# A change to a kernel

A Trainium2 kernel in raw Bass. Each change is traced through the code before it is run; then its result is given, and at the end why.

## The inputs

From the reference program:

~~~python
D_MODEL = 1024
BATCH = 1
SEQ = 512
DEPTH = 1
DEC_BATCH = 8
DEC_SEQ = 4
PAST_LEN = 1024
PAGE_SIZE = 128
MIX_WIDTH = D_MODEL
N_HEADS = 8
HEAD_DIM = 64
N_KV_HEADS = 4
KV_GROUP = N_HEADS // N_KV_HEADS
ATT_WIDTH = N_HEADS * HEAD_DIM
KV_WIDTH = N_KV_HEADS * HEAD_DIM
MOBA_BLOCK = 256
MOBA_TOP_K = 3
Q_BLOCK = 32
GM_WIDTH = MIX_WIDTH - ATT_WIDTH
GM_GROUPS = 8
GM_GROUP_DIM = GM_WIDTH // GM_GROUPS
GM_CHUNK = 128
IN_COLS = ATT_WIDTH + 2 * KV_WIDTH + ATT_WIDTH + 3 * GM_WIDTH
NORM_EPS = 1e-6
LN_EPS = 1e-5
kernel_name = "hymba_moba_gmlp_decoder_step"
_drawn_inputs = setup_inputs
def setup_inputs(seed: int = 0) -> dict:
    key = jax.random.key(seed)
    ks = jax.random.split(key, 14)
    n_pages = PAST_LEN // PAGE_SIZE
    n_used = DEC_BATCH * n_pages
    n_phys = n_used + max(1, n_used // 4)
    nrm = jax.random.normal
    page_table = jax.random.permutation(ks[4], n_phys)[:n_used].reshape(DEC_BATCH, n_pages).astype(jnp.int32)
    return {
        "x_prompt": nrm(ks[0], (BATCH, SEQ, D_MODEL), jnp.float32),
        "x_sample": nrm(ks[1], (DEC_BATCH, DEC_SEQ, D_MODEL), jnp.float32),
        "cache_k": nrm(ks[2], (DEPTH, n_phys, PAGE_SIZE, N_KV_HEADS, HEAD_DIM), jnp.float32),
        "cache_v": nrm(ks[3], (DEPTH, n_phys, PAGE_SIZE, N_KV_HEADS, HEAD_DIM), jnp.float32),
        "page_table": page_table,
        "g_pre": 1.0 + 0.05 * nrm(ks[5], (DEPTH, D_MODEL), jnp.float32),
        "w_in": nrm(ks[6], (DEPTH, D_MODEL, IN_COLS), jnp.float32) * D_MODEL ** -0.5,
        "g_sgu": 1.0 + 0.05 * nrm(ks[7], (DEPTH, GM_WIDTH), jnp.float32),
        "w_spatial": nrm(ks[8], (DEPTH, GM_GROUPS, GM_CHUNK, GM_CHUNK), jnp.float32) * GM_CHUNK ** -0.5,
        "b_spatial": 1.0 + 0.1 * nrm(ks[9], (DEPTH, GM_GROUPS, GM_CHUNK), jnp.float32),
        "w_out": nrm(ks[10], (DEPTH, MIX_WIDTH, D_MODEL), jnp.float32) * MIX_WIDTH ** -0.5,
        "g_post": 1.0 + 0.05 * nrm(ks[11], (DEPTH, D_MODEL), jnp.float32),
    }
def setup_inputs(seed=0):
    import zlib
    import numpy as np
    out = dict(_drawn_inputs(seed))
    spreads = {}
    factors = {}
    for name, (base, spread) in spreads.items():
        noise = np.random.default_rng([zlib.crc32(name.encode()), seed]).standard_normal(out[name].shape)
        drawn = base * np.exp(spread * noise) if base else spread * noise
        out[name] = __import__('jax').numpy.asarray(drawn.astype(out[name].dtype))
    for name, factor in factors.items():
        out[name] = (out[name] * factor).astype(out[name].dtype)
    return out
~~~

## The kernel

This version passes the check below. Parts that the changes do not touch are left out, as marked.

~~~python
from contextlib import ExitStack
import concourse.bass as bass
from concourse import mybir
fp32 = mybir.dt.float32
f32r = mybir.dt.float32r
bf16 = mybir.dt.bfloat16
i32 = mybir.dt.int32
ALU = mybir.AluOpType
ACT = mybir.ActivationFunctionType
AX = mybir.AxisListType
P = 128
D = 1024
KD = D // P
SEQ, DEC_B, DEC_T = 512, 8, 4
SMP = DEC_B * DEC_T
TOK = SEQ + SMP
HALVES = [slice(0, SEQ // 2), slice(SEQ // 2, TOK)]
WIDE = TOK - SEQ // 2
MIX_COLS = [slice(0, SEQ // 2), slice(SEQ // 2, SEQ)]
HEADS, KVH, HD = 8, 4, 64
KVW = KVH * HD
PAGE, PAGES = 128, 8
BLOCK = 256
NBLK = PAGE * PAGES // BLOCK
GRP, GCH = 8, 64
NEG = -1.0e30
RMS_EPS, LN_EPS = 1e-6, 1e-5
QSCALE = HD ** -0.5
Q_T, K_T, V_T, GA_T, U_T, VS_T, GG_T = 0, 4, 6, 8, 12, 16, 20
ORDER = ([("q", j, Q_T + j) for j in range(4)] + [("k", j, K_T + j) for j in range(2)]
# ... lines 31 to 33 left out
NT = len(ORDER)
TILE_OF = {(kind, j): n for n, (kind, j, _) in enumerate(ORDER)}
OUT_CHUNKS = [(hf, kp) for hf in range(2) for kp in range(4)]
NW = NT + len(OUT_CHUNKS)
# ... lines 38 to 79 stand in the diff
        if h in [2 * TILE_OF["gg", gp] + 3 for gp in range(3)]:
            after(h, ("SP", (h - 3) // 2 - TILE_OF["gg", 0]))
        if u < len(UNITS):
            after(h, ("PSC", u), ("PN", u))
# ... lines 84 to 106 left out
T_OF, T_FREED_BY = {}, []
# ... lines 108 to 111 left out
    T_OF[_s] = len(T_FREED_BY)
    T_FREED_BY.extend(_by)
def freed(uses, n):
    return uses[n], sum(x == uses[n] for x in uses[:n + 1])
Z_FREED_BY = [{"q": "dve", "k": "dve", "v": "act", "vs": "act", "u": "act", "ga": "dve", "gg": "dve"}[kind]
              for kind, _, _ in ORDER for _ in range(2)]
HALF_BEFORE = {}
# ... lines 119 to 121 left out
    HALF_BEFORE[_s] = _h
# ... lines 123 to 125 left out
def lo_by(n):
    return "pool" if n < 2 or 13 <= n <= NT else "dve"
# ... lines 128 to 131 left out
def w_load_count(n):
    return sum(16 if 2 * m < NT else 32 for m in range(n // 2 % 2, n // 2 + 1, 2) if m)
def position(kind):
    return {s: n for n, s in enumerate(s for s in SCHEDULE if s[0] == kind)}
# ... lines 136 to 142 stand in the diff
    return slice(tt * P, tt * P + ROWS[tt])
def build(nc, x_prompt, x_sample, cache_k, cache_v, page_table, g_pre, w_in, g_sgu, w_spatial,
          b_spatial, w_out, g_post, y_prompt, y_sample, k_prompt, v_prompt, k_sample, v_sample,
          sgu_sample):
    n_phys = cache_k.shape[1]
# ... lines 148 to 155 left out
    with ExitStack() as ctx:
        def sem(name):
            return ctx.enter_context(nc.semaphore(name))
# ... lines 159 to 163 left out
        def place(name, shape, dt, at):
            return nc.alloc_sbuf_tensor_at(name, shape, dt, offset=at)
        R_H = region(2 * KD * TOK * 4)
        act_hi = place("act_hi", [P, KD, TOK], f32r, R_H)
        act_lo = place("act_lo", [P, KD, TOK], f32r, R_H + KD * TOK * 4)
# ... lines 169 to 179 stand in the diff
        w_hi = place("w_hi", [P, 2, D], f32r, R_W + 16384)
        w_lo = place("w_lo", [P, 2, D], f32r, R_W + 24576)
        R_Q = region(32768)
        x_sb = place("x_sb", [P, TT, D], fp32, R_Q)
        xn = place("xn", [P, 3, D], fp32, R_Q + 20480)
        q_st = place("q_st", [P, HEADS, SEQ], f32r, R_Q)
        k_hi = place("k_hi", [P, KVH, SEQ], f32r, R_Q + 16384)
        k_lo = place("k_lo", [P, KVH, SEQ], f32r, R_Q + 24576)
# ... lines 188 to 190 left out
        R_V = region(4096 + 8192 + 10240)
# ... lines 192 to 196 left out
        v_st = place("v_st", [P, 4, KVH, 2 * HD], f32r, R_V + 4096)
        vn = place("vn", [P, TT, 512], fp32, R_V + 12288)
        VW = KVW + 2
        R_P = 24576 + 4 * 4 * VW * 4
        R_D = region(R_P + 4096 + 4096)
        k_ring = place("k_ring", [P, 2, 4, KVW], fp32, R_D)
        x_sq = place("x_sq", [P, D], fp32, R_D + 8192)
# ... lines 204 to 212 stand in the diff
        probs = place("probs", [P, 2, 2, SEQ], fp32, R_D)
        pT_hi = place("pT_hi", [P, 2, 4, 2, P], f32r, R_D + 8192)
        pT_lo = place("pT_lo", [P, 2, 4, 2, P], f32r, R_D + 16384)
        y_sb = place("y_sb", [P, TT, D], fp32, R_D)
# ... lines 217 to 223 stand in the diff
            for d in shape[1:]:
                size *= d
            return place(name, shape, dt, region(-(-size * (2 if dt == bf16 else 4) // 32) * 32))
        ident = small("ident", [P, P])
# ... lines 228 to 235 left out
        R_O = region(2048)
        o_tmp = place("o_tmp", [HD, 2, 256], fp32, R_O)
# ... lines 238 to 251 left out
        q_s = small("q_s", [P, 4, SMP])
        att_s = q_s
        kv_s = small("kv_s", [SMP, 514])
        R_OD = region(1024)
        od = place("od", [P, KVW], fp32, R_OD)
        k_own = place("k_own", [SMP, 8, SMP], fp32, R_OD)
# ... lines 258 to 270 left out
        x_ss, x_sd, x_rs = stat[:, 0:5], stat[:, 5:10], stat[:, 10:15]
# ... lines 272 to 278 left out
        def psum(name, cols):
            return ctx.enter_context(nc.psum_tensor(name, [P, cols], fp32))
        Z = [psum("Z0", 512), psum("Z1", 512)]
# ... lines 282 to 288 stand in the diff
        x_in = [sem(f"x_in{t}") for t in range(TT)]
        xr_in = [sem(f"xr_in{t}") for t in range(TT)]
        gpre_in, wsp_in, b_in, gsgu_in, pages_in, gpost_in = (
            sem(n) for n in ("gpre_in", "wsp_in", "b_in", "gsgu_in", "pages_in", "gpost_in"))
        w_in_s = [sem("w_in0"), sem("w_in1")]
# ... lines 294 to 304 stand in the diff
        ug_done = sem("ug_done")
        x_std = sem("x_std")
        xn_done = sem("xn_done")
        xt_full = sem("xt_full")
        x_hi = sem("x_hi")
        x_split = sem("x_split")
# ... lines 311 to 313 left out
        z_free = {"act": sem("z_free_act"), "dve": sem("z_free_dve")}
        z_hi = sem("z_hi")
        t_full = sem("t_full")
# ... lines 317 to 323 stand in the diff
        dsc, down, own_taken = sem("dsc"), sem("down"), sem("own_taken")
        d_bias = sem("d_bias")
        d_exp = sem("d_exp")
        dpv = sem("dpv")
        od_done = sem("od_done")
# ... lines 329 to 335 left out
        o_hi = sem("o_hi")
        att_done = sem("att_done")
# ... lines 338 to 351 left out
            return k_ring[:, m % 2, :, :] if m % 4 < 2 else k_ring2[:, m % 2, :, :]
        def bank_free(eng, n):
# ... lines 354 to 363 stand in the diff
            return zga[:, k, cs] if k < KVH else zgg[:, k - KVH, cs]
        def mix_ready(eng, k, half):
            eng.wait_ge(z_full, 2 * NT - 1 + half)
            if k < KVH:
                eng.wait_ge(att_done, 4 * k + 2 + 2 * half)
# ... lines 369 to 391 left out
            return (w_hi if hi else w_lo)[:, n % 2, :]
        block = ctx.enter_context(nc.Block())
# ... lines 394 to 400 stand in the diff
                    for n in (2 * m - 4, 2 * m - 3):
                        sp.wait_ge(w_split[lo_by(n)], lo_count(n))
                    if 2 * (m - 2) >= NT:
                        sp.wait_ge(ys, m - 1 - NT // 2)
                if 2 * m < NT:
                    col = ORDER[2 * m][2] * P
                    dst, src = w_raw[:, m % 2, :].rearrange("p (k c) -> p k c", k=KD), w_in_v[:, :, col:col + 2 * P]
# ... lines 408 to 446 left out
            queue = []
            for m in range(2, NW // 2):
                queue.append((2 * (2 * m - 4) + 0.1 if 2 * m < NT + 6 else 2 * NT + 1, load_w, m))
            for m in range(4, 16):
# ... lines 451 to 457 stand in the diff
            queue.sort(key=lambda q: q[0])
            rest_at = HALF_BEFORE["PSC", 15] + 0.7
# ... lines 460 to 478 left out
        def _(pool):
            count = [0]
            def link(ins):
                count[0] += 1
                ins.then_inc(pool_step, 1)
                pool.wait_ge(pool_step, count[0])
# ... lines 485 to 491 left out
            pool.wait_ge(pool_step, 6)
            def select(t, pattern, op, fill, base, mult):
# ... lines 494 to 499 stand in the diff
            for c in range(KVH):
                for r in range(2):
                    m = own_mask[32 * c:32 * c + 32, r, :].rearrange("p (b t) -> p b t", t=DEC_T)
# ... lines 503 to 507 left out
            select(bd_mask[:, :, :], [[-4, DEC_B], [0, DEC_T]], ALU.is_ge, 0.0, 0, 1)
            select(bd_mask[:, :, :], [[4, DEC_B], [0, DEC_T]], ALU.is_ge, 0.0, 3, -1)
            for n in range(1, 4):
# ... lines 511 to 519 stand in the diff
                    .then_inc(w_split["pool"], 1)
            split_lo(0)
            split_lo(1)
            pool.wait_ge(xn_done, 2 * TT)
            nc.gpsimd.memset(v_ring[:, :, :, KVW:VW], 1.0).then_inc(ones_made, 1)
            pool.dma_start(wsp[:, :, :], w_spatial[0].rearrange("g t s -> t g s")).then_inc(wsp_in, 16)
            pool.wait_ge(wsp_in, 16)
            nc.gpsimd.affine_select(out=wsp[:, :, :], in_=wsp[:, :, :], pattern=[[0, GRP], [-1, P]],
                                    compare_op=ALU.is_ge, fill=0.0, base=0, channel_multiplier=1)\
# ... lines 529 to 549 stand in the diff
                    src = kvn[:, tt % 2, :] if tt < 4 else kv_s[:, :]
                    pool.wait_ge(t_free["act"], freed(T_FREED_BY, T_OF[s])[1])
                    landed = stored_kv[tt % 2] if tt < 4 else stored_kvs
                    pool.dma_start(kv_rows(k_prompt, k_sample, tt), src[:, 0:KVW]).then_inc(landed, 16)
                    pool.dma_start(kv_rows(v_prompt, v_sample, tt), src[:, KVW:2 * KVW]).then_inc(landed, 16)
# ... lines 555 to 564 left out
                elif kind == "LNM":
                    tt = s[1]
                    R = ROWS[tt]
# ... lines 568 to 581 left out
        def _(act):
            chain = [0]
            def link(ins):
                chain[0] += 1
                ins.then_inc(act_chain, 1)
                act.wait_ge(act_chain, chain[0])
# ... lines 588 to 594 left out
            def x_stats(tt):
                R = ROWS[tt]
# ... lines 597 to 604 left out
            for s in SCHEDULE:
                kind = s[0]
                if kind == "XT":
                    tt = s[1]
                    R = ROWS[tt]
# ... lines 610 to 623 left out
                elif kind == "Z":
                    n, half = s[1], s[2]
                    h = 2 * n + half
                    what, j, _ = ORDER[n]
                    if half == 0 and n >= 1:
                        split_hi(n + 1)
                    cols = HALVES[half]
# ... lines 631 to 645 stand in the diff
                        if n == TILE_OF["vs", 0] and half == 0:
                            act.wait_ge(t_full, T_OF["WT",] + 2)
# ... lines 648 to 654 stand in the diff
                        if g >= 2:
                            act.wait_ge(z_free["dve"], freed(Z_FREED_BY, GATE_HALVES[g - 2])[1])
                        nc.scalar.activation(th[:, g % 2, 0:wide], bank[:, 0:wide], ACT.Tanh, scale=0.5).then_inc(z_hi, 1)
# ... lines 658 to 661 left out
                elif kind == "KVN":
                    n, tt = T_OF[s], s[1]
                    R = ROWS[tt]
# ... lines 665 to 668 left out
                    if tt < 4:
                        act.wait_ge(t_free["act"], freed(T_FREED_BY, n)[1])
                        nc.scalar.activation(v_st[:, tt, :, 0:HD], kvn[:, tt % 2, KVW:].rearrange("p (h d) -> p h d", h=KVH), ACT.Copy)\
                            .then_inc(vst_hi, 1)
# ... lines 673 to 681 stand in the diff
                        cs = slice(n * P, (n + 1) * P)
                        nc.scalar.activation(pd[:, cs], S[:, cs], ACT.Exp, bias=bbias[:, n // 2, n % 2:n % 2 + 1])
# ... lines 684 to 690 left out
                elif kind == "VSN":
                    tt = s[1]
                    R = ROWS[tt]
# ... lines 694 to 728 left out
                elif kind == "ATT":
                    u = s[1]
                    act.wait_ge(ppv, u + 1)
                    if u >= 2:
                        act.wait_ge(att_done, u - 1)
                    nc.scalar.activation(o_tmp[:, u % 2, :], O[o_bank(u)][HD:P, 0:256], ACT.Copy).then_inc(o_hi, 1)
                elif kind == "MIX":
                    k, half = s[1], s[2]
                    mix_ready(act, k, half)
                    nc.scalar.activation(act_hi[:, k, MIX_COLS[half]], mixed(k, MIX_COLS[half]), ACT.Copy).then_inc(mix_hi, 1)
                elif kind == "YF":
# ... lines 740 to 745 left out
                elif kind in ("Y", "YS", "YH", "Y2"):
                    for c in OUT_SPLITS.get(s, []):
                        split_hi(NT + c)
                    def squares(hf, tt):
# ... lines 750 to 756 left out
                        R = ROWS[tt]
# ... lines 758 to 763 left out
                    elif kind == "Y2":
                        tt = s[1]
                        R = ROWS[tt]
# ... lines 767 to 771 left out
        def _(dve):
            chain = [0]
            def link(ins):
                chain[0] += 1
                ins.then_inc(dve_chain, 1)
                dve.wait_ge(dve_chain, chain[0])
# ... lines 778 to 781 left out
            def x_norm(tt):
                R = ROWS[tt]
                dve.wait_ge(x_std, tt + 1)
                link(nc.vector.reciprocal(x_rs[0:R, tt:tt + 1], x_sd[0:R, tt:tt + 1]))
                if tt >= 3:
# ... lines 787 to 793 stand in the diff
                if kind == "XT":
# ... lines 795 to 801 stand in the diff
                        dve.wait_ge(x_hi, 2 * tt + 2 if tt == 4 else 2 * tt + kk + 1)
                        nc.vector.tensor_tensor(act_lo[:, 4 * kk:4 * kk + 4, tokens(tt)],
                                                X_BANK[tt][kk][:, 0:4 * R].rearrange("p (k t) -> p k t", k=4),
                                                act_hi[:, 4 * kk:4 * kk + 4, tokens(tt)].bitcast(fp32), ALU.subtract)\
                            .then_inc(x_split, 1)
# ... lines 807 to 812 left out
                elif kind == "ZE":
                    n, half = s[1], s[2]
                    h = 2 * n + half
                    what, j, _ = ORDER[n]
                    cols = HALVES[half]
                    wide = cols.stop - cols.start
                    bank, half0 = Z[h % 2], SEQ // 2
# ... lines 820 to 840 stand in the diff
                        dst = zga if what == "ga" else zgg
                        dve.wait_ge(z_hi, 12 + g + 1)
                        if g == 0:
                            dve.wait_ge(t_full, T_OF["VSN", 4] + 1)
# ... lines 845 to 864 left out
                elif kind == "KVN":
                    tt = s[1]
                    if tt < 4:
                        dve.wait_ge(vst_hi, tt + 1)
                        nc.vector.tensor_tensor(v_st[:, tt, :, HD:], kvn[:, tt % 2, KVW:].rearrange("p (h d) -> p h d", h=KVH),
                                                v_st[:, tt, :, 0:HD].bitcast(fp32), ALU.subtract).then_inc(vst_done, 1)
                elif kind == "KTR":
                    m = s[1]
                    dve.wait_ge(k_in[m % 4], 64 * (m // 4 + 1))
                    if m >= 4:
# ... lines 875 to 889 stand in the diff
                    link(nc.vector.tensor_reduce(omax, own_s[:, :, :], AX.X, ALU.max))
                elif kind == "DSM":
                    r = s[1]
                    dve.wait_ge(dsc, 4 * r + 4)
# ... lines 894 to 953 left out
                elif kind == "VSN":
                    tt, n = s[1], T_OF[s]
                    R = ROWS[tt]
# ... lines 957 to 969 left out
                elif kind == "LNM":
                    tt = s[1]
                    R = ROWS[tt]
# ... lines 973 to 983 left out
                elif kind == "PN":
                    u = s[1]
                    keys = P * (UNITS[u][1] + 1)
                    for g in range(2):
                        dve.wait_ge(p_exp, 2 * u + g + 1)
                        link(nc.vector.reciprocal(rsum[:, u % 2, g:g + 1], psums[:, u % 2, g:g + 1]))
                        part = probs[:, u % 2, g, 0:keys]
                        nc.vector.tensor_scalar(part, part, rsum[:, u % 2, g:g + 1], 0.5, ALU.mult, ALU.mult).then_inc(p_norm, 1)
                elif kind == "PTR":
                    u, n = s[1], T_OF[s]
                    blocks = UNITS[u][1] + 1
                    for g in range(2):
                        dve.wait_ge(pT_hi_done, 2 * u + g + 1)
                        nc.vector.tensor_tensor(pT_lo[:, u % 2, 0:blocks, g, :],
                                                T[(n + g) % 2][:, 0:blocks * P].rearrange("p (j q) -> p j q", q=P),
                                                pT_hi[:, u % 2, 0:blocks, g, :].bitcast(fp32), ALU.subtract)\
                            .then_inc(t_free["dve"], 1)
                elif kind == "ATT":
                    u = s[1]
# ... lines 1003 to 1013 stand in the diff
                    dve.wait_ge(b_in, 32)
                    if gp:
                        dve.wait_ge(sp_done, gp)
                    nc.vector.tensor_tensor(sp_sum[:, :].rearrange("p (c t) -> p c t", t=P), T[n % 2][:, :].rearrange("p (c t) -> p c t", t=P),
                                                 b_bc[:, gp, :].unsqueeze(1).broadcast_to([P, 4, P]), ALU.add).then_inc(t_free["dve"], 1)
# ... lines 1019 to 1021 left out
                elif kind == "SPS":
# ... lines 1023 to 1025 left out
                    src = T[n % 2][:, 0:4 * SMP].rearrange("p (g b t) -> p g b t", g=4, t=DEC_T)
# ... lines 1027 to 1049 left out
                elif kind in ("Y", "YS", "YH", "Y2"):
                    for c in OUT_SPLITS.get(s, []):
                        split_lo(NT + c)
                    def scaled(hf, tt, n):
                        R = ROWS[tt]
# ... lines 1055 to 1066 left out
                    elif kind == "Y2":
                        tt = s[1]
                        n = TT + Y_ORDER.index(tt)
                        R = ROWS[tt]
# ... lines 1071 to 1074 left out
                        for hf in range(2):
                            cs = slice(hf * 512, (hf + 1) * 512)
                            dve.wait_ge(y_out, n + 1 if hf else tt + 1)
                            nc.vector.scalar_tensor_tensor(y_sb[0:R, tt, cs], y_sb[0:R, tt, cs], y_rs[0:R, tt:tt + 1],
                                                           x_res[0:R, tt, cs], ALU.mult, ALU.add).then_inc(y_done, 1)
        @block.tensor
        def _(pe):
            mm = nc.tensor.matmul
# ... lines 1083 to 1090 stand in the diff
                    pe.wait_ge(xn_done, 2 * tt + kk + 1)
                    for k in range(4):
                        last = nc.tensor.transpose(X_BANK[tt][kk][:, k * R:(k + 1) * R],
                                                   xn[0:R, tt % 3, (4 * kk + k) * P:(4 * kk + k + 1) * P], ident[0:R, 0:R])
                    last.then_inc(xt_full, 1)
            def project(hf, tt, kp, first, end):
                R = ROWS[tt]
                for e in range(2):
# ... lines 1099 to 1102 left out
                    last = mm(Y[hf][tt][0:R, :], act_hi[:, k, tokens(tt)], wl, start=False, stop=(end and e == 1))
                return last
            for s in SCHEDULE:
# ... lines 1106 to 1140 left out
                elif kind == "KVN":
# ... lines 1142 to 1146 left out
                    for j in range(4):
                        last = turn(n, j * P, kv32[:, j, tokens(tt)], P, ROWS[tt])
                    last.then_inc(t_full, 1)
                elif kind == "DSC":
# ... lines 1151 to 1169 stand in the diff
                                last = mm(O[0][32 * c:32 * c + 32, r * SMP:(r + 1) * SMP], q_own[:, r, c, e, :, :].rearrange("p b q -> p (b q)"), k_own[:, 2 * c + e, :],
                                          start=(e == 0), stop=(e == 1))
                    last.then_inc(down, 1)
                elif kind == "DPT":
                    r = s[1]
                    pe.wait_ge(d_exp, r + 1)
                    for e in range(2):
                        bank_free(pe, n + e)
                        for j in range(4):
                            last = turn(n + e, j * P, pd[:, (4 * e + j) * P:(4 * e + j + 1) * P], P, P)
# ... lines 1180 to 1203 left out
                elif kind == "DOT":
# ... lines 1205 to 1207 left out
                    for c in range(2):
                        last = turn(n, c * P, od[:, c * P:(c + 1) * P], P, P)
                    last.then_inc(t_full, 1)
                elif kind == "VSN":
# ... lines 1212 to 1215 left out
                    for j in range(4):
                        last = turn(n, j * P, zvs[:, j, tokens(tt)], P, ROWS[tt])
                    last.then_inc(t_full, 1)
                elif kind == "PSC":
# ... lines 1220 to 1227 stand in the diff
                    for g in range(2):
                        if u:
                            pe.wait_ge(p_exp, 2 * u - 1 + g)
# ... lines 1231 to 1235 left out
                elif kind == "PTR":
                    u = s[1]
                    for g in range(2):
                        pe.wait_ge(p_norm, 2 * u + g + 1)
                        bank_free(pe, n + g)
                        for j in range(UNITS[u][1] + 1):
                            last = turn(n + g, j * P, probs[:, u % 2, g, j * P:(j + 1) * P], P, P)
                        last.then_inc(t_full, 1)
                elif kind == "PPV":
                    u = s[1]
                    kvh, i = UNITS[u]
                    by, count = freed(T_FREED_BY, T_OF["PTR", u] + 1)
                    pe.wait_ge(t_free[by], count)
                    if u == 0:
                        pe.wait_ge(vst_done, 4)
                        pe.wait_ge(own_taken, 1)
                    for v in o_bank_before(u):
                        pe.wait_ge(att_done, v + 1)
                    if o_bank(u) and not o_bank_before(u):
                        pe.wait_ge(od_done, 2)
                    for j in range(i + 1):
                        for e, part in enumerate((pT_hi, pT_lo)):
                            last = mm(O[o_bank(u)][:, 0:256], v_st[:, j, kvh, :], part[:, u % 2, j, :, :].rearrange("p g q -> p (g q)"),
                                      start=(j == 0 and e == 0), stop=(j == i and e == 1))
                    last.then_inc(ppv, 1)
                elif kind == "SP":
                    gp = s[1]
                    bank_free(pe, n)
                    pe.wait_ge(vn_done, TT)
                    for c in range(4):
                        for e in range(2):
                            g = 2 * gp + e
                            last = mm(T[n % 2][e * HD:(e + 1) * HD, c * P:(c + 1) * P], vn[:, c, g * GCH:(g + 1) * GCH], wspT[:, g, :], start=True, stop=True)
# ... lines 1269 to 1322 left out
def kernel(**inputs):
# ... lines 1324 to 1328 left out
    for name in _INS:
        a = np.ascontiguousarray(inputs[name])
        arrays[f"in_{name}"] = a
        args.append(nc.dram_tensor(f"in_{name}", a.shape, mybir.dt.from_np(a.dtype), kind="ExternalInput").ap())
# ... lines 1333 to 1337 left out
~~~

## The check

Each version is built for the chip and then run in the instruction-level simulator with its race detector on. The run must end, and the outputs must be finite and agree with the reference within bounds. A version can fail by a data race, a semaphore race, a deadlock, NaN or inf, wrong values, a read of memory that it has not written, or a refusal by the build. The simulator fills memory that was never written with NaN and refuses most reads of bytes that still belong to an earlier tile.

## Change 1, to the kernel above

~~~diff
--- before.py
+++ after.py
@@ -38,42 +38,44 @@
 TT = 5
 ROWS = [P] * 4 + [SMP]
 Y_ORDER = [4, 0, 1, 2, 3]
+WARM = 2
 UNITS = [(kvh, i) for kvh in range(KVH) for i in range(4)]
 def schedule():
     s = [("XT", tt) for tt in range(TT)] + [("Z", 0, 0), ("ZE", 0, 0), ("Z", 0, 1), ("ZE", 0, 1)]
     side = {}
     def after(n, *steps):
         side.setdefault(n, []).extend(steps)
-    for m, h in enumerate((2, 4, 5, 7, 9, 10, 11, 13, 14, 16, 17, 18, 21, 22, 23, 25)):
+    for m, h in enumerate((3, 4, 5, 6, 9, 10, 11, 12, 15, 16, 17, 18, 21, 22, 23, 24)):
         after(h, ("KTR", m))
     after(5, ("WT",))
     after(6, ("WB",))
-    for u, h in enumerate((9, 9, 11, 14, 20, 20, 23, 26)):
-        after(h, ("DSC", u))
+    after(8, ("DSC", 0), ("DSC", 1))
+    after(12, ("KOW",))
+    after(13, ("DSC", 2), ("DSC", 3), ("DOWN",))
+    after(14, ("OWN",), ("DSM", 0))
+    after(16, ("DEX", 0))
     after(16, ("KVN", 4), ("KVN", 0))
     for n in range(3):
         after(17 + n, ("KVN", 1 + n))
-    after(17, ("DOWN",))
-    after(18, ("DSM", 0))
-    after(19, ("DEX", 0))
-    after(20, ("DPT", 0))
-    for pg in range(8):
-        after(21 + pg * 7 // 8, ("DPV", 0, pg))
-    after(26, ("DSM", 1))
-    after(27, ("DEX", 1))
-    after(28, ("DOD", 0))
-    after(29, ("DOT", 0))
+    after(18, ("DPT", 0))
+    after(20, ("DSC", 4), ("DSC", 5), ("DPV", 0, 0), ("DPV", 0, 1))
+    after(22, ("DPV", 0, 2), ("DPV", 0, 3))
+    after(24, ("DPV", 0, 4), ("DPV", 0, 5))
+    for n, h in enumerate((24, 25, 27, 28, 29)):
+        after(h, ("VSN", n))
+    after(25, ("DSC", 6), ("DSC", 7), ("DPV", 0, 6), ("DPV", 0, 7))
+    after(26, ("DSM", 1), ("DOD", 0))
+    after(27, ("DOT", 0))
+    after(28, ("DEX", 1))
     after(29, ("DPT", 1))
-    for n in range(TT):
-        after(24 + n, ("VSN", n))
-    after(29, ("LN",))
+    after(30, ("LN",))
     for n, tt in enumerate((4, 0, 1, 2, 3)):
         after(31 + 2 * n, ("LNM", tt))
     for pg in range(8):
-        after(30 + pg, ("DPV", 1, pg))
-    after(38, ("DOD", 1))
-    after(39, ("DOT", 1))
-    after(42, ("AS",))
+        after(30 + pg // 2, ("DPV", 1, pg))
+    after(34, ("DOD", 1))
+    after(35, ("DOT", 1))
+    after(40, ("AS",))
     first = 30
     for h in range(first, 2 * NT):
         u = h - first
@@ -136,7 +138,7 @@
 MIX_N = position("MIX")
 LNM_N = position("LNM")
 def o_bank(u):
-    return u % 2 if HALF_BEFORE["PPV", u] > HALF_BEFORE["DOD", 1] + 1 else 0
+    return u % 2 if HALF_BEFORE["PPV", u] > HALF_BEFORE["DOD", 1] else 0
 def o_bank_before(u):
     return [v for v in range(u) if o_bank(v) == o_bank(u)][-1:]
 def tokens(tt):
@@ -169,11 +171,13 @@
         ZB = 4 * TOK * 4
         R_Z = region(3 * ZB)
         zu = place("zu", [P, 4, TOK], fp32, R_Z)
-        qbd = [place("qbd0", [P, 4, KVH, 2, 32], fp32, R_Z), place("qbd1", [P, 4, KVH, 2, 32], fp32, R_Z + ZB // 2)]
+        qbd = place("qbd", [P, 2, 4, KVH, 2, 32], fp32, R_Z)
         zvs = place("zvs", [P, 4, TOK], fp32, R_Z + ZB)
         zga = place("zga", [P, 4, TOK], fp32, R_Z + ZB)
         kv32 = place("kv32", [P, 4, TOK], fp32, R_Z + 2 * ZB)
         zgg = place("zgg", [P, 4, TOK], fp32, R_Z + 2 * ZB)
+        g_row = place("g_row", [1, D], fp32, R_Z + ZB)
+        ones_row = place("ones_row", [1, P], fp32, R_Z + ZB + 4096)
         wsp = place("wsp", [P, GRP, P], fp32, R_Z + ZB)
         R_W = region(16384 + 16384)
         w_raw = place("w_raw", [P, 2, 2 * D], fp32, R_W)
@@ -204,9 +208,6 @@
         k_ring2 = place("k_ring2", [P, 2, 4, KVW], fp32, R_V + 12288)
         kT = place("kT", [P, 2, 2, 4, 8, 32], fp32, R_D + 8192)
         v_ring = place("v_ring", [P, 4, 4, VW], fp32, R_D + 24576)
-        qk_hi = place("qk_hi", [P, 2, SEQ], f32r, R_D + R_P)
-        qk_lo = place("qk_lo", [P, 2, SEQ], f32r, R_D + R_P + 4096)
-        g_pre_bc = place("g_pre_bc", [P, D], fp32, R_D + 24576)
         pd = place("pd", [P, PAGE * PAGES], fp32, R_D + R_P)
         pdT = place("pdT", [P, 4, 8, 32], fp32, R_D + R_P + 4096)
         q_own = place("q_own", [32, 2, KVH, 2, 4, 8], fp32, R_D + R_P)
@@ -217,7 +218,6 @@
         g_post_bc = place("g_post_bc", [P, D], fp32, R_D + 24576)
         b_bc = place("b_bc", [P, 4, P], fp32, R_D + 28672)
         th = place("th", [P, 2, WIDE], fp32, R_D + R_P)
-        att = place("att", [P, 2, P], fp32, R_D + R_P + 2304)
         sp_sum = place("sp_sum", [P, 512], fp32, R_D + R_P + 4096)
         def small(name, shape, dt=fp32):
             size = 1
@@ -282,7 +282,7 @@
         T = [psum("T0", 512), psum("T1", 512)]
         S = psum("S", 1024)
         O = [psum("O0", 512), psum("O1", 512)]
-        X_BANK = [[S[:, 0:512], S[:, 512:1024]], [O[0][:, :], O[1][:, :]], [T[0][:, :], T[1][:, :]],
+        X_BANK = [[S[:, 0:512], S[:, 512:1024]], [O[0][:, :], O[1][:, :]], [O[0][:, :], O[1][:, :]],
                   [S[:, 0:512], S[:, 512:1024]], [Z[1][:, 0:256], Z[1][:, 256:512]]]
         Y = [[Z[0][:, :], S[:, 0:512], S[:, 512:1024], Z[1][:, :], O[0][:, :]],
              [T[1][:, :], O[1][:, :], Z[0][:, :], S[:, 0:512], T[0][:, :]]]
@@ -294,11 +294,11 @@
         w_first = [sem("w_first0"), sem("w_first1")]
         k_in = [sem(f"k_in{n}") for n in range(4)]
         v_in = [sem(f"v_in{n}") for n in range(4)]
-        staged = [sem(f"staged{n}") for n in range(6)]
         stored_kv = [sem("stored_kv0"), sem("stored_kv1")]
         stored_kvs = sem("stored_kvs")
         stored, stored_sgu = sem("stored"), sem("stored_sgu")
         consts_made = sem("consts_made")
+        g_full = sem("g_full")
         pool_step = sem("pool_step")
         wsp_masked = sem("wsp_masked")
         vn_done = sem("vn_done")
@@ -317,7 +317,7 @@
         t_free = {"act": sem("t_free_act"), "dve": sem("t_free_dve")}
         vst_hi, vst_done = sem("vst_hi"), sem("vst_done")
         rep_done = sem("rep_done")
-        qbd_done = sem("qbd_done")
+        qbd_done, qbd_act = sem("qbd_done"), sem("qbd_act")
         kt_done = sem("kt_done")
         ones_made = sem("ones_made")
         k_own_done = sem("k_own_done")
@@ -354,10 +354,16 @@
             if n >= 2:
                 by, count = freed(T_FREED_BY, n - 2)
                 eng.wait_ge(t_free[by], count)
+            else:
+                eng.wait_ge(xn_done, 2 * TT)
         def z_bank_free(eng, h):
             if h >= 2:
                 by, count = freed(Z_FREED_BY, h - 2)
                 eng.wait_ge(z_free[by], count)
+        def qbd_block(x, g, e):
+            frm = g * HD + e * 32
+            to = qbd[32 * x:32 * x + 32, :, :, :, e, 8 * x:8 * x + 8].rearrange("p r b k (t g) -> p k (r b) t g", g=2)[:, :, :, :, g]
+            return to, q_s[frm:frm + 32, :, :].rearrange("p k (b t) -> p k b t", t=DEC_T)
         def y_src(hf, tt):
             return Y[hf][tt] if tt < 4 else y_sum[:, hf, :]
         def mixed(k, cs):
@@ -394,7 +400,7 @@
         @block.sync
         def _(sp):
             sp.dma_start(x_sb[:, 0, :], x_src[0]).then_inc(x_in[0], 16)
-            sp.dma_start(g_pre_bc[:, :], g_pre[0:1, :].broadcast_to([P, D])).then_inc(gpre_in, 16)
+            sp.dma_start(g_row[:, :], g_pre[0:1, :]).then_inc(gpre_in, 16)
             sp.dma_start(x_sb[:, 1, :], x_src[1]).then_inc(x_in[1], 16)
             def load_w(m):
                 if m >= 2:
@@ -451,7 +457,7 @@
                 queue.append((HALF_BEFORE["KTR", m - 4] + 0.5, load_k, m))
             for m in range(16):
                 if m < 4:
-                    queue.append((14.8 + m, load_v, m))
+                    queue.append((16.8 + m, load_v, m))
                 else:
                     step = ("DPV", (m - 4) // 8, (m - 4) % 8)
                     queue.append((HALF_BEFORE[step] + 0.6, load_v, m))
@@ -494,6 +500,7 @@
                 link(nc.gpsimd.affine_select(out=t, in_=t, pattern=pattern, compare_op=op, fill=fill,
                                              base=base, channel_multiplier=mult))
             select(ident[:, :], [[-1, P]], ALU.not_equal, 1.0, 0, 1)
+            nc.gpsimd.memset(ones_row[:, :], 1.0)
             nc.gpsimd.memset(rank4[:, 0:1], 1.0).then_inc(consts_made, 1)
             select(ident_h[:, :], [[-1, P]], ALU.not_equal, 1.0, 0, 1)
             select(causal[:, :], [[-1, P]], ALU.is_ge, NEG, 0, 1)
@@ -511,9 +518,7 @@
                 nc.gpsimd.memset(rank4[:, n:n + 1], float(n + 1))
             nc.gpsimd.memset(st[:, :], 0.0)
             nc.gpsimd.memset(kv_s[:, 512:514], 1.0)
-            for r in range(2):
-                ins = nc.gpsimd.memset(qbd[r][:, :, :, :, :], 0.0)
-            ins.then_inc(consts_made, 1)
+            nc.gpsimd.memset(qbd[:, :, :, :, :, :].rearrange("p r b k e c -> p (r b k e c)"), 0.0).then_inc(consts_made, 1)
             def split_lo(n):
                 pool.wait_ge(w_hi_done, split_count(n))
                 nc.gpsimd.tensor_tensor(w_split_tile(False, n), w_tile(n), w_split_tile(True, n).bitcast(fp32), ALU.subtract)\
@@ -529,21 +534,7 @@
                 .then_inc(wsp_masked, 1)
             for s in SCHEDULE:
                 kind = s[0]
-                if kind == "ZE" and ORDER[s[1]][0] in ("q", "k") and s[2] == 1:
-                    n = s[1]
-                    what, j, _ = ORDER[n]
-                    pool.wait_ge(z_free["dve"], freed(Z_FREED_BY, 2 * n + 1)[1])
-                    for e in range(2):
-                        rows, of = slice(e * HD, (e + 1) * HD), slice(0, HD)
-                        lo_rows = slice(HD, P)
-                        if what == "q":
-                            pool.dma_start(q_st[of, 2 * j + e, :], qk_hi[rows, n % 2, :]).then_inc(staged[n], 16)
-                            pool.dma_start(q_st[lo_rows, 2 * j + e, :], qk_lo[rows, n % 2, :]).then_inc(staged[n], 16)
-                        else:
-                            for half in (of, lo_rows):
-                                pool.dma_start(k_hi[half, 2 * j + e, :], qk_hi[rows, n % 2, :]).then_inc(staged[n], 16)
-                                pool.dma_start(k_lo[half, 2 * j + e, :], qk_lo[rows, n % 2, :]).then_inc(staged[n], 16)
-                elif kind == "Z" and s[2] == 0 and s[1] >= 1 and lo_by(s[1] + 1) == "pool":
+                if kind == "Z" and s[2] == 0 and s[1] >= 1 and lo_by(s[1] + 1) == "pool":
                     split_lo(s[1] + 1)
                 elif kind == "KVN":
                     tt = s[1]
@@ -631,15 +622,27 @@
                     wide = cols.stop - cols.start
                     bank, half0 = Z[h % 2], SEQ // 2
                     act.wait_ge(z_full, h + 1)
-                    if what in ("q", "k"):
-                        if n >= 2:
-                            act.wait_ge(staged[n - 2], 64 if n - 2 < 4 else 128)
-                        if what == "k":
-                            link(nc.scalar.activation(kv32[:, j, cols], bank[:, 0:wide], ACT.Copy))
-                        elif half == 1:
+                    if what == "q":
+                        if half == 1:
                             link(nc.scalar.activation(q_s[:, j, :], bank[:, half0:wide], ACT.Copy, scale=QSCALE))
-                        nc.scalar.activation(qk_hi[:, n % 2, half * half0:(half + 1) * half0], bank[:, 0:half0], ACT.Copy,
-                                             scale=QSCALE if what == "q" else 1.0).then_inc(z_hi, 1)
+                        for e in range(2):
+                            ins = nc.scalar.activation(q_st[0:HD, 2 * j + e, half * half0:(half + 1) * half0],
+                                                       bank[e * HD:(e + 1) * HD, 0:half0], ACT.Copy, scale=QSCALE)
+                        ins.then_inc(z_hi, 1)
+                        if (n, half) == (3, 1):
+                            act.wait_ge(consts_made, 2)
+                            for x in (2, 3):
+                                for g in range(2):
+                                    for e in range(2):
+                                        ins = nc.scalar.activation(*qbd_block(x, g, e), ACT.Copy)
+                            ins.then_inc(qbd_act, 1)
+                    elif what == "k":
+                        link(nc.scalar.activation(kv32[:, j, cols], bank[:, 0:wide], ACT.Copy))
+                        for e in range(2):
+                            for to in range(2):
+                                ins = nc.scalar.activation(k_hi[to * HD:(to + 1) * HD, 2 * j + e, half * half0:(half + 1) * half0],
+                                                           bank[e * HD:(e + 1) * HD, 0:half0], ACT.Copy)
+                        ins.then_inc(z_hi, 1)
                     elif what == "v":
                         nc.scalar.activation(kv32[:, 2 + j, cols], bank[:, 0:wide], ACT.Copy).then_inc(z_free["act"], 1)
                     elif what == "vs":
@@ -648,7 +651,7 @@
                         nc.scalar.activation(zvs[:, j, cols], bank[:, 0:wide], ACT.Gelu_apprx_tanh).then_inc(z_free["act"], 1)
                     elif what == "u":
                         if half == 0:
-                            act.wait_ge(dsc, 4 if j < 2 else 8)
+                            act.wait_ge(dsc, 8 if j else 4)
                         nc.scalar.activation(zu[:, j, cols], bank[:, 0:wide], ACT.Gelu_apprx_tanh).then_inc(z_free["act"], 1)
                     else:
                         g = GATE_HALVES.index(h)
@@ -673,9 +676,6 @@
                 elif kind == "DEX":
                     r = s[1]
                     act.wait_ge(d_bias, r + 1)
-                    if r == 0:
-                        act.wait_ge(staged[4], 128)
-                        act.wait_ge(staged[5], 128)
                     if r:
                         act.wait_ge(t_full, T_OF["DPT", r - 1] + 3)
                     for n in range(8):
@@ -787,7 +787,7 @@
                     dve.wait_ge(xt_full, 2 * tt - 4)
                 for kk in range(2):
                     cs = slice(kk * 512, (kk + 1) * 512)
-                    nc.vector.scalar_tensor_tensor(xn[0:R, tt % 3, cs], x_sb[0:R, tt, cs], x_rs[0:R, tt:tt + 1], g_pre_bc[0:R, cs],
+                    nc.vector.scalar_tensor_tensor(xn[0:R, tt % 3, cs], x_sb[0:R, tt, cs], x_rs[0:R, tt:tt + 1], T[kk][0:R, :],
                                                    ALU.mult, ALU.mult).then_inc(xn_done, 1)
             for s in SCHEDULE:
                 kind = s[0]
@@ -795,7 +795,7 @@
                     tt = s[1]
                     R = ROWS[tt]
                     if tt == 0:
-                        dve.wait_ge(gpre_in, 16)
+                        dve.wait_ge(g_full, 2)
                         x_norm(0)
                         x_norm(1)
                     for kk in range(2):
@@ -820,21 +820,21 @@
                     if what in ("q", "k"):
                         cs = slice(half * half0, (half + 1) * half0)
                         dve.wait_ge(z_hi, h + 1)
-                        ins = nc.vector.scalar_tensor_tensor(qk_lo[:, n % 2, cs], bank[:, 0:half0], QSCALE if what == "q" else 1.0,
-                                                             qk_hi[:, n % 2, cs].bitcast(fp32), ALU.mult, ALU.subtract)
+                        for e in range(2):
+                            src = bank[e * HD:(e + 1) * HD, 0:half0]
+                            if what == "q":
+                                ins = nc.vector.scalar_tensor_tensor(q_st[HD:P, 2 * j + e, cs], src, QSCALE,
+                                                                     q_st[0:HD, 2 * j + e, cs].bitcast(fp32), ALU.mult, ALU.subtract)
+                                continue
+                            for to in (slice(0, HD), slice(HD, P)):
+                                ins = nc.vector.tensor_tensor(k_lo[to, 2 * j + e, cs], src, k_hi[to, 2 * j + e, cs].bitcast(fp32), ALU.subtract)
                         ins.then_inc(z_free["dve"], 1)
-                        if n in (3, 4) and half == 1:
-                            if n == 3:
-                                dve.wait_ge(consts_made, 2)
-                            for r in range(2):
-                                for x in (0, 1) if n == 3 else (2, 3):
-                                    rows = slice(32 * x, 32 * x + 32)
-                                    for g in range(2):
-                                        for e in range(2):
-                                            frm = g * HD + e * 32
-                                            to = qbd[r][rows, :, :, e, 8 * x:8 * x + 8].rearrange("p b k (t g) -> p k b t g", g=2)[:, :, :, :, g]
-                                            src = q_s[frm:frm + 32, :, 16 * r:16 * r + 16].rearrange("p k (b t) -> p k b t", t=DEC_T)
-                                            ins = nc.vector.tensor_copy(to, src)
+                        if (n, half) == (3, 1):
+                            dve.wait_ge(consts_made, 2)
+                            for x in (0, 1):
+                                for g in range(2):
+                                    for e in range(2):
+                                        ins = nc.vector.tensor_copy(*qbd_block(x, g, e))
                             ins.then_inc(qbd_done, 1)
                     elif what in ("ga", "gg"):
                         g = GATE_HALVES.index(h)
@@ -875,15 +875,16 @@
                         dve.wait_ge(dsc, m // 2 - 1)
                     nc.vector.transpose(kT[:, m // 2 % 2, m % 2, :, :, :].rearrange("p q a j -> p (q a j)"),
                                         k_slot(m).rearrange("p q c -> p (q c)")).then_inc(kt_done, 1)
-                elif kind == "DOWN":
-                    dve.wait_ge(t_free["act"], freed(T_FREED_BY, T_OF["KVN", 4])[1])
-                    nc.vector.transpose(k_own[:, :, :].rearrange("p a t -> p (a t)"), kv_s[:, 0:KVW]).then_inc(k_own_done, 1)
-                    dve.wait_ge(qbd_done, 2)
-                    for n in range(6):
-                        dve.wait_ge(staged[n], 64 if n < 4 else 128)
+                elif kind == "KOW":
+                    dve.wait_ge(z_hi, 12)
+                    for b in range(4):
+                        nc.vector.tensor_copy(k_own[:, :, :].rearrange("p (j b) t -> p b j t", b=4)[:, b, :, :],
+                                              kv32[32 * b:32 * b + 32, 0:2, SEQ:TOK]).then_inc(k_own_done, 1)
+                    dve.wait_ge(qbd_done, 1)
                     for r in range(2):
                         nc.vector.tensor_copy(q_own[:, r, :, :, :, :].rearrange("p c e b q -> p (c e) b q"),
-                                              qbd[r][0:32, :, :, :, 0:8].rearrange("p b c e q -> p (c e) b q")).then_inc(k_own_done, 1)
+                                              qbd[0:32, r, :, :, :, 0:8].rearrange("p b c e q -> p (c e) b q")).then_inc(k_own_done, 1)
+                elif kind == "OWN":
                     dve.wait_ge(down, 1)
                     nc.vector.tensor_tensor(own_s[:, :, :], O[0][:, 0:2 * SMP].rearrange("p (r x) -> p r x", r=2), own_mask[:, :, :], ALU.add).then_inc(own_taken, 1)
                     dve.wait_ge(own_taken, 1)
@@ -1003,11 +1004,11 @@
                     kvh, i = UNITS[u]
                     dve.wait_ge(o_hi, u + 1)
                     for g in range(2):
-                        link(nc.vector.tensor_tensor(att[g * HD:(g + 1) * HD, u % 2, :], O[o_bank(u)][0:HD, g * P:(g + 1) * P],
+                        link(nc.vector.tensor_tensor(O[o_bank(u)][g * HD:(g + 1) * HD, 256:256 + P], O[o_bank(u)][0:HD, g * P:(g + 1) * P],
                                                      o_tmp[:, u % 2, g * P:(g + 1) * P], ALU.add))
                     dve.wait_ge(z_free["dve"], freed(Z_FREED_BY, 2 * TILE_OF["ga", kvh] + i // 2)[1])
                     part = zga[:, kvh, i * P:(i + 1) * P]
-                    nc.vector.tensor_tensor(part, part, att[:, u % 2, :], ALU.mult).then_inc(att_done, 1)
+                    nc.vector.tensor_tensor(part, part, O[o_bank(u)][:, 256:256 + P], ALU.mult).then_inc(att_done, 1)
                 elif kind == "SP":
                     gp, n = s[1], T_OF[s]
                     dve.wait_ge(t_full, n + 1)
@@ -1083,8 +1084,15 @@
             def turn(n, col, in_, rows, out_rows):
                 return nc.tensor.transpose(T[n % 2][0:out_rows, col:col + rows], in_, ident[0:rows, 0:rows])
             pe.wait_ge(consts_made, 1)
+            for _ in range(WARM):
+                mm(Z[0][:, 0:P], ident[:, :], ident[:, :], start=True, stop=True)
+            pe.wait_ge(gpre_in, 16)
+            for kk in range(2):
+                mm(T[kk][:, :], ones_row[:, :], g_row[:, 512 * kk:512 * kk + 512], start=True, stop=True).then_inc(g_full, 1)
             def turn_x(tt):
                 R = ROWS[tt]
+                if tt == 2:
+                    pe.wait_ge(x_split, 4)
                 if tt == 3:
                     pe.wait_ge(x_split, 2)
                 for kk in range(2):
@@ -1151,19 +1159,19 @@
                     u = s[1]
                     r, b = u // 4, u % 4
                     if u == 0:
-                        pe.wait_ge(qbd_done, 2)
+                        pe.wait_ge(qbd_done, 1)
+                        pe.wait_ge(qbd_act, 1)
                     pe.wait_ge(kt_done, 2 * u + 2)
                     if r:
                         pe.wait_ge(d_exp, r)
                     for e in range(2):
                         for c in range(KVH):
-                            last = mm(S[32 * c:32 * c + 32, b * 256:(b + 1) * 256], qbd[r][:, b, c, e, :],
+                            last = mm(S[32 * c:32 * c + 32, b * 256:(b + 1) * 256], qbd[:, r, b, c, e, :],
                                       kT[:, u % 2, :, :, 2 * c + e, :].rearrange("p h q j -> p (h q) j"),
                                       start=(e == 0), stop=(e == 1))
                     last.then_inc(dsc, 1)
                 elif kind == "DOWN":
-                    pe.wait_ge(qbd_done, 2)
-                    pe.wait_ge(k_own_done, 3)
+                    pe.wait_ge(k_own_done, 6)
                     for r in range(2):
                         for e in range(2):
                             for c in range(KVH):
@@ -1220,8 +1228,7 @@
                     u = s[1]
                     kvh, i = UNITS[u]
                     if i == 0:
-                        pe.wait_ge(staged[kvh], 64)
-                        pe.wait_ge(staged[4 + kvh // 2], 128)
+                        pe.wait_ge(z_free["dve"], 12)
                     if u == 0:
                         pe.wait_ge(d_exp, 2)
                     keys = max(2 * P, P * (i + 1))
~~~

### Trace

1. Hunks in order.
   - Schedule: KTR, DSC, DOWN, DSM, DEX, DPT, DPV, VSN, LN, DOD, DOT and AS move; KOW and OWN are new steps. `o_bank` drops `+ 1`.
   - `qbd` becomes one tile. `g_row` and `ones_row` are placed in R_Z+ZB. `qk_hi`, `qk_lo`, `g_pre_bc` and `att` go.
   - `X_BANK[2]` moves from T to O.
   - Semaphores: `staged` out, `g_full` and `qbd_act` in. `bank_free` gains a wait for n < 2.
   - `qbd_block` is added. SP loads `g_row`; the load_v times shift.
   - Pool: memset of `ones_row`, one `qbd` memset, staging DMAs removed.
   - ACT: q and k go straight into `q_st` and `k_hi`, and half of qbd; the `dsc` wait for u changes; the DEX staged waits go.
   - DVE: gain read from T, lo parts written directly, half of qbd, KOW/OWN, ATT scratch in O columns 256:384.
   - PE: warm matmuls, gain broadcast, the waits of turn_x, DSC, DOWN and PSC.

2. Gain broadcast. `ones_row` is memset on Pool before the `rank4` memset that raises `consts_made`; PE waits 1. Each Pool core finishes its share of one instruction before the next, so the later completion covers core 0's row. `gpre_in` 16 covers `g_row`. K=1 fp32 matmuls fill T0 and T1, 512 columns each, one bank. DVE waits `g_full` 2. The multiply has one PSUM tensor, which the Trainium skill's PSUM page allows.

3. Are T0, T1 or `g_row` overwritten early? T's first turn waits `xn_done` 10 = 2·5. `wsp` (4096 B) lies exactly on `g_row`, and its DMA follows `pool.wait_ge(xn_done, 2 * TT)`, itself after both matmuls. `ones_row` ends at byte 4608 of ZB = 8704; zvs is written only after later PE work. Ordered.

4. `X_BANK[2]` on O. `turn_x(2)` waits `x_split` 4 = tiles 0 and 1, two each, so both readers of O are finished. Could that deadlock? DVE's steps XT 0 and 1 need `x_hi` 4, hence `xt_full` 4, from turn_x(0) and (1). x_norm(3) needs `xt_full` 2 and x_norm(4) needs 4. Nothing before it needs turn_x(2).

5. q path. ACT writes `q_st[0:HD]` from bank rows 0:64 or 64:128; the kept `o_tmp` copy already moves rows 64:128 to 0:64. DVE's subtraction waits `z_hi` h+1 and writes rows 64:128; its inputs are one PSUM and one SBUF tensor, so the start-partition rule for two SBUF inputs is not touched. Does `q_st` land on live `x_sb`/`xn`? The first write follows z_full 1, after all XT transposes in PE order, and those need all of xn_done. Closed.

6. k path: four ACT copies (e × to), then four DVE subtractions. `z_hi` counts 12 over six tiles, matching `12 + g + 1` at the gates. z_free["dve"] is 8 + 4 = 12 after k, which is the new PSC wait. The ping-pong of qk with its staged wait has no buffer left to protect.

7. qbd size: 2·4·4·2·32·4 = 8192 B inside 8704. The (r b) merge is legal: r stride 1024 is 4 × b stride 256. ACT writes rows 64:128, DVE rows 0:64, both after `consts_made` 2; all `q_s` writes are linked before `z_hi` 8. DSC 0 waits `qbd_done` and `qbd_act`.

8. zu over qbd: zu tile j covers 2176 B. j=0 is 0..2176, inside r=0 (0..4096), so dsc 4. j=1 is 2176..4352 and enters r=1, so dsc 8. `8 if j else 4` fits. KOW also reads qbd: could u j=0 overtake it? VSN at 24 places the four vs tiles before then and v before KVN at 16, so u's z_full comes after DOWN on PE, which waited `k_own_done` 6.

9. KOW: a = 4j + b, b = partition // 32, the same blocks that the old transpose gave. It waits `z_hi` 12, after the linked kv32 copies. Increments: 4 + 2 = 6. `q_own` sits on `pd`, which DEX 0 writes only after OWN, after `down`.
   The old DOWN wait on KVN 4's evacuation is gone; who orders `kv_s` for later PE readers? KVN 1, two T turns later, takes the same bank through `bank_free`, and DPV starts at 20. That closes it.

10. Schedule counts. DSC 0,1 need KTR 0–3 (3–6) at 8. KTR 4 at 9 needs dsc 1. DSC 2,3 at 13 need KTR 7 at 12. KTR 8 at 15 needs dsc 3; KTR 10 at 17 needs dsc 4. DSC 4,5 at 20 need KTR 11 at 18 and d_exp 1 (DEX 0 at 16). KTR 12 at 21 needs dsc 5. DSC 7 at 25 needs KTR 15 at 24. ACT's u j=1 wait of dsc 8 follows that. PSC at 30 needs d_exp 2 from DEX 1 at 28, whose DSM is at 26. No cycle appears.

11. Buffers shifted by schedule: v loads start at 16.8, before DPV at 20. k_ring2 on vn: VSN 0 and 1 land on KTR 14's slot (23), VSN 2 and 3 on KTR 15's (24). `th` follows DPT 1 through PE order. The body of VSN is left out.

12. ATT scratch: DVE writes fp32 PSUM, 256..384 of 512 columns, after `o_hi`, linked. The next PPV in that bank waits `att_done` of its predecessor, so neither PE nor ACT meets DVE there. The last multiply has one PSUM input.

13. `o_bank`: with DOD 1 at 34, a PPV at 35 or later may take O1, and its first use waits `od_done` 2, raised earlier in DVE order. DPV's own lines are left out, but that wait covers their bank.

14. Warm matmuls write Z0, which PE itself restarts later; `ident` is complete by the linked select.

15. No fault found. The riskiest new access is ACT writing `zu` over the packed `qbd`; `act.wait_ge(dsc, 8 if j else 4)` together with DOWN's `k_own_done` 6 closes it. What remains is in unprinted lines (schedule assembly, DPV, VSN). The forecast is a pass.

Verdict before the run: it passes the check (chance of passing: 80 in 100).

### Result

The version passed the check.

## Why change 1 passed

A near version failed with a data race:

~~~text
PsumBankConflict: PSUM bank conflict (core 0): PE WRITE(O0) and the earlier DVE READ(O0) both use PSUM bank 6, partitions 0-31, and nothing orders them: the earlier instruction is DVE instruction #215 and engine PE is only synchronized with DVE instructions through #211.
Prior Instruction I-3349 : DVE TensorTensor wait:S[z_free_dve]>=13 out=[dt.float32@zga_54_set:[[2176, 128], [1, 128]]] in=[dt.float32@zga_54_set:[[2176, 128], [1, 128]], dt.float32@O0_set:[[512, 128], [1, 128]]] op=AluOpType.mult  update:S[att_done]++1
[cut]
~~~

From that version to this one (the hunks that bear on the fault; 2 others are left out):

~~~diff
--- before.py
+++ after.py
@@ -138,4 +138,8 @@
 MIX_N = position("MIX")
 LNM_N = position("LNM")
+def o_bank(u):
+    return u % 2 if HALF_BEFORE["PPV", u] > HALF_BEFORE["DOD", 1] else 0
+def o_bank_before(u):
+    return [v for v in range(u) if o_bank(v) == o_bank(u)][-1:]
 def tokens(tt):
     return slice(tt * P, tt * P + ROWS[tt])
@@ -279,6 +283,4 @@
         S = psum("S", 1024)
         O = [psum("O0", 512), psum("O1", 512)]
-        def o_at(u, rows, cols):
-            return O[0][rows, 256 * (u % 2) + cols.start:256 * (u % 2) + cols.stop]
         X_BANK = [[S[:, 0:512], S[:, 512:1024]], [O[0][:, :], O[1][:, :]], [O[0][:, :], O[1][:, :]],
                   [S[:, 0:512], S[:, 512:1024]], [Z[1][:, 0:256], Z[1][:, 256:512]]]
@@ -1003,9 +1005,9 @@
                     dve.wait_ge(o_hi, u + 1)
                     for g in range(2):
-                        link(nc.vector.tensor_tensor(o_at(u, slice(g * HD, (g + 1) * HD), slice(0, P)), o_at(u, slice(0, HD), slice(g * P, (g + 1) * P)),
+                        link(nc.vector.tensor_tensor(O[o_bank(u)][g * HD:(g + 1) * HD, 256:256 + P], O[o_bank(u)][0:HD, g * P:(g + 1) * P],
                                                      o_tmp[:, u % 2, g * P:(g + 1) * P], ALU.add))
                     dve.wait_ge(z_free["dve"], freed(Z_FREED_BY, 2 * TILE_OF["ga", kvh] + i // 2)[1])
                     part = zga[:, kvh, i * P:(i + 1) * P]
-                    nc.vector.tensor_tensor(part, part, o_at(u, slice(0, P), slice(0, P)), ALU.mult).then_inc(att_done, 1)
+                    nc.vector.tensor_tensor(part, part, O[o_bank(u)][:, 256:256 + P], ALU.mult).then_inc(att_done, 1)
                 elif kind == "SP":
                     gp, n = s[1], T_OF[s]
@@ -1255,9 +1257,11 @@
                         pe.wait_ge(vst_done, 4)
                         pe.wait_ge(own_taken, 1)
-                    if u >= 2:
-                        pe.wait_ge(att_done, u - 1)
+                    for v in o_bank_before(u):
+                        pe.wait_ge(att_done, v + 1)
+                    if o_bank(u) and not o_bank_before(u):
+                        pe.wait_ge(od_done, 2)
                     for j in range(i + 1):
                         for e, part in enumerate((pT_hi, pT_lo)):
-                            last = mm(o_at(u, slice(0, P), slice(0, 256)), v_st[:, j, kvh, :], part[:, u % 2, j, :, :].rearrange("p g q -> p (g q)"),
+                            last = mm(O[o_bank(u)][:, 0:256], v_st[:, j, kvh, :], part[:, u % 2, j, :, :].rearrange("p g q -> p (g q)"),
                                       start=(j == 0 and e == 0), stop=(j == i and e == 1))
                     last.then_inc(ppv, 1)
~~~

The easiest place to break is the attention output. The change moves the `att` scratch out of SBUF into `O[o_bank(u)][:, 256:256 + P]`, so the DVE multiply that raises `att_done` now reads the PSUM bank that the PE fills for another unit.

In the near version `o_at` put both unit parities in `O[0]`, at column offset `256 * (u % 2)`. PPV waited `att_done, u - 1`, which covers units 0 to u-2. Unit u-1's final multiply could still be reading O0 while the PE wrote unit u in disjoint columns. The message names that pair: a DVE mult on zga and O0 raising `att_done` (#215), and a PE write to O0 ordered only through #211.

Here `for v in o_bank_before(u): pe.wait_ge(att_done, v + 1)` waits for the last unit that used the same bank, and that increment sits on the multiply itself. When banks alternate, units u-1 and u are in different banks. O1's first use has `od_done, 2`.

The deciding rule is on the skill's PSUM page and in the message: two engines may not meet in one bank and quadrant, even at disjoint columns. Before the change the multiply read `att` in SBUF.

The trace in hindsight. Step 12 decided it: scratch in columns 256 to 384 of the unit's own bank, with the next PPV there waiting `att_done` of its predecessor. Step 15 ranks `zu` over `qbd` as riskiest; the near run points instead at step 12's bank. Recounts agree: 8192 B of qbd in 8704, `z_hi` 12, `z_free["dve"]` 12, `k_own_done` 6, and KTR 12 needing dsc 5. Step 13's "raised earlier in DVE order" and step 9's `bank_free` in KVN rest on left-out lines, as does step 8's tile order. The simulator's pass settles these doubts for the checker; no chip run is shown.

To carry over. When scratch moves from SBUF into a PSUM bank that another engine refills, check that the refill waits for the scratch's last read by any unit in that bank; disjoint columns do not separate them.
